# A change to a kernel

A Trainium2 kernel in raw Bass. Each change is traced through the code before it is run; then its result is given, and at the end why.

## The inputs

From the reference program:

~~~python
D_MODEL = 1024
BATCH = 1
SEQ = 512
DEPTH = 2
DEC_BATCH = 8
DEC_SEQ = 4
PAST_LEN = 2048
PAGE_SIZE = 128
HEAD_DIM = 64
EPS = 1e-6
ROPE_THETA = 10000.0
NEG_INF = -1e30
BIG = 1e9
FOX_HEADS = 8
FOX_WIDTH = FOX_HEADS * HEAD_DIM
FOX_QBLOCK = 128
FOX_GATE_BIAS = 4.0
POOL_WINDOWS = (2, 4, 8, 16)
POOL_GROUPS = len(POOL_WINDOWS)
POOL_WIDTH = D_MODEL - FOX_WIDTH
POOL_GROUP_CH = POOL_WIDTH // POOL_GROUPS
POOL_BUF = max(POOL_WINDOWS) - 1
AB_IN = 3 * FOX_WIDTH + FOX_HEADS + POOL_WIDTH
NSA_HEADS = D_MODEL // HEAD_DIM
NSA_KV_HEADS = 4
NSA_KV_WIDTH = NSA_KV_HEADS * HEAD_DIM
NSA_BRANCHES = 3
NSA_IN = NSA_HEADS * HEAD_DIM + 6 * NSA_KV_WIDTH + NSA_BRANCHES * NSA_HEADS
CMP_BLOCK = 32
CMP_STRIDE = 16
CMP_HIDDEN = 256
SEL_BLOCK = 64
SEL_TOPK = 16
WINDOW = 512
NSA_QBLOCK = 32
D_FF = ((8 * D_MODEL + 3 * 256 - 1) // (3 * 256)) * 256
N_AB = (DEPTH + 1) // 2
N_NSA = DEPTH // 2
kernel_name = 'fox_pool_nsa_adaln_decoder_step'
~~~

The reference program's inputs, by name, type and shape:

~~~text
x_prompt: float32 [1, 512, 1024]
x_sample: float32 [8, 4, 1024]
cache_fox_k: float32 [1, 160, 128, 8, 64]
cache_fox_v: float32 [1, 160, 128, 8, 64]
cache_fox_logf: float32 [1, 160, 128, 8]
state_pool: float32 [1, 8, 15, 512]
cache_nsa_kc: float32 [1, 160, 128, 4, 64]
cache_nsa_vc: float32 [1, 160, 128, 4, 64]
cache_nsa_ks: float32 [1, 160, 128, 4, 64]
cache_nsa_vs: float32 [1, 160, 128, 4, 64]
state_nsa_kw: float32 [1, 8, 512, 4, 64]
state_nsa_vw: float32 [1, 8, 512, 4, 64]
page_table: int32 [8, 16]
c_prompt: float32 [1, 1024]
c_sample: float32 [8, 1024]
w_mod: float32 [2, 1024, 6144]
b_mod: float32 [2, 6144]
norm_mix: float32 [2, 1024]
norm_ffn: float32 [2, 1024]
w_up: float32 [2, 1024, 5632]
w_down: float32 [2, 2816, 1024]
ab_w_in: float32 [1, 1024, 2056]
ab_b_fgate: float32 [1, 8]
ab_q_norm: float32 [1, 64]
ab_k_norm: float32 [1, 64]
ab_pool_map: float32 [1, 4, 128, 128]
ab_pool_scale: float32 [1, 512]
ab_w_out: float32 [1, 1024, 1024]
nsa_w_in: float32 [1, 1024, 2608]
nsa_b_gate: float32 [1, 48]
nsa_q_norm: float32 [1, 64]
nsa_k_norm: float32 [1, 3, 64]
nsa_cmp_pos_k: float32 [1, 32, 64]
nsa_cmp_w1_k: float32 [1, 2048, 256]
nsa_cmp_w2_k: float32 [1, 256, 64]
nsa_cmp_pos_v: float32 [1, 32, 64]
nsa_cmp_w1_v: float32 [1, 2048, 256]
nsa_cmp_w2_v: float32 [1, 256, 64]
nsa_w_out: float32 [1, 1024, 1024]
~~~

## The kernel

This version passes the check below. Parts that the changes do not touch are left out, as marked.

~~~python
from contextlib import ExitStack, contextmanager
import numpy as np
import concourse.bass as bass
from concourse import mybir
F32 = mybir.dt.float32
I32 = mybir.dt.int32
U32 = mybir.dt.uint32
F32R = mybir.dt.float32r
ALU = mybir.AluOpType
ACT = mybir.ActivationFunctionType
AX = mybir.AxisListType
ds = bass.ds
P = 128
D = 1024
KD = D // P
TP = 512
NB = 8
TS = 4
NS = NB * TS
NT = TP + NS
HALF = NT // 2
PT_TILES = TP // P
PAST = 2048
PAGE = 128
HD = 64
EPS = 1e-6
NEG = -1e30
BIG = 1e9
TINY = 2.0 ** -126
FH = 8
DFF = 2816
KF = DFF // P
NSA_BR = 3
STRIDE = 16
CPP = PAGE // STRIDE
RUN = 16
NCMP = PAST // STRIDE - 1
NCMP_P = TP // STRIDE - 1
NSEL = PAST // 64 + 1
POOLW = (2, 4, 8, 16)
SCALE = HD ** -0.5
# ... lines 42 to 47 stand in the diff
class Chain:
    def __init__(self, engine, semaphore):
        self.engine, self.semaphore = engine, semaphore
    def __call__(self, instruction):
        instruction.then_inc(self.semaphore, 1)
        self.engine.wait_ge(self.semaphore, 1)
        self.engine.sem_clear(self.semaphore)
class Kernel:
# ... lines 56 to 66 left out
            def sb(name, shape, dt=F32):
                return held.enter_context(nc.sbuf_tensor(f"{name}_{number}", shape, dt))
            def sem(name):
                made.append(held.enter_context(nc.semaphore(f"{name}_{number}")))
                return made[-1]
# ... lines 72 to 77 left out
            def _(pool):
                if drain:
                    pool.dma_reset(range(min(s.num for s in semaphores), max(s.num for s in semaphores) + 1))
                for s in semaphores:
                    pool.sem_clear(s)
    def keep(self, name, shape, dt=F32):
        return self.top.enter_context(self.nc.sbuf_tensor(name, shape, dt))
    def setup(self):
        nc, i = self.nc, self.i
        self.ps = self.top.enter_context(nc.psum_tensor("ps", [P, 8, 512], F32))
        ps = self.ps
# ... lines 89 to 93 left out
        self.ident, self.bd, self.rot, self.after, self.dmask = (part(P) for _ in range(5))
        self.cos, self.sin = part(NT), part(NT)
        self.rcount = part(4 * RUN).rearrange("p (g n) -> p g n", g=4)
        self.ones = part(P)
        self.cmask = part(PT_TILES * NCMP_P).rearrange("p (i c) -> p i c", i=PT_TILES)
        self.cvalid = part(1)
        self.overlap = part(NSEL)
        self.sel8 = part(NS)
        self.pmod = part(1)
        self.VT = self.keep("VT", [P, P])
        self.CT = self.keep("CT", [P, 82])
        self.X = self.keep("X", [P, KD, NT])
        self.H = self.keep("H", [P, KD, NT])
# ... lines 107 to 113 stand in the diff
            XR = sb("XR", [P, 5, D])
            PG, PF = sb("PG", [P, NB], I32), sb("PF", [P, 3, NB])
            vec_in, x_in, c_in, pg_in = sem("vec_in"), sem("x_in"), sem("c_in"), sem("pg_in")
            silu, tr, xev, dc = sem("silu"), sem("tr"), sem("xev"), sem("dc")
            n_vec = 15
            with nc.Block() as block:
                @block.sync
                def _(sp):
                    sp.dma_start(self.pages[:, :], i["page_table"].rearrange("(o b) n -> o (b n)", o=1)).then_inc(vec_in, 16)
                    sp.dma_start(CN[:, :], i["const"][:, 0:CONST]).then_inc(c_in, 16)
# ... lines 124 to 131 left out
                    for n, gain in enumerate(gains):
                        sp.dma_start(R2[76 + n:77 + n, :].rearrange("o (e d) -> o e d", e=2),
                                     gain.unsqueeze(1).to_broadcast([1, 2, HD])).then_inc(vec_in, 16)
# ... lines 135 to 137 left out
                def _(pool):
                    pool.dma_start(PG[:, :], i["page_table_t"].unsqueeze(1).to_broadcast([P // CPP, CPP, NB])).then_inc(pg_in, 16)
                @block.scalar
                def _(act):
                    act.wait_ge(vec_in, 16 * n_vec)
                    nc.scalar.activation(R2[0:72, :], R2[0:72, :], ACT.Silu).then_inc(silu, 1)
                @block.tensor
                def _(pe):
# ... lines 146 to 158 left out
                    nc.tensor.transpose(ps[:, 0, P:P + 82], R2[:, :], self.ident[0:82, 0:82]).then_inc(tr, 1)
                @block.vector
                def _(dve):
                    link = Chain(dve, dc)
                    for k in range(KD):
                        dve.wait_ge(tr, k + 2)
                        nc.vector.tensor_copy(X[:, k, 0:TP], ps[:, 2 + k % 6, :]).then_inc(xev, 1)
# ... lines 166 to 178 left out
    def modulation(self):
        nc, i, ps = self.nc, self.i, self.ps
        SLOTS = 4
        KH = KD // 2
        rounds = 12 // SLOTS
        with self.stage() as (sb, sem):
            W = sb("Wmod", [P, SLOTS, KD, 512])
# ... lines 186 to 268 left out
    def adaln(self, l, which):
        nc, ps, X, H, mod = self.nc, self.ps, self.X, self.H, self.mod
        with self.stage() as (sb, sem):
            V, R, T = sb("V", [P, NT]), sb("R", [P, NT]), sb("T", [P, NT])
# ... lines 273 to 293 left out
                def _(pe):
                    for k in range(KD):
                        pe.wait_ge(sq, k + 1)
                        for n in range(2):
                            last = nc.tensor.matmul(ps[:, n, 0:HALF], self.ones, H[:, k, n * HALF:(n + 1) * HALF],
                                                    start=(k == 0), stop=(k == KD - 1))
                    last.then_inc(ms, 1)
# ... lines 301 to 324 left out
    def linear(self, name, w, K, blocks, x, out=None, residual=None):
        nc, ps = self.nc, self.ps
# ... lines 327 to 340 left out
            dc, x_high, x_cut = sem("dc"), sem("x_high"), sem("x_cut")
# ... lines 342 to 430 left out
        nc, ps, H = self.nc, self.ps, self.H
# ... lines 432 to 449 left out
                    def _(sp):
                        for u in range(2):
                            sp.sem_inc(free[u], 1)
                        with sp.Fori(0, KF) as c:
                            for u in range(2):
                                take(sp, free[u])
                                sp.dma_start(RAW[:, u, :, :], up[:, :, u, ds(c * P, P)]).then_inc(full[u], 16)
# ... lines 457 to 519 left out
        nc, ps, X = self.nc, self.ps, self.X
# ... lines 521 to 536 left out
                def _(dve):
                    for t in range(5):
                        w = P if t < 4 else NS
                        for half in range(2):
                            dve.wait_ge(tr, 2 * t + half + 1)
                            nc.vector.tensor_copy(Y[0:w, t, half * 512:(half + 1) * 512], ps[0:w, (2 * t + half) % 8, :]).then_inc(ev, 1)
                @block.sync
                def _(sp):
                    for t in range(4):
                        sp.wait_ge(ev, 2 * t + 2)
                        sp.dma_start(self.o["y_prompt"][0, t * P:(t + 1) * P, :], Y[:, t, :]).then_inc(st, 16)
                    sp.wait_ge(ev, 10)
                    sp.dma_start(self.o["y_sample"].rearrange("b t d -> (b t) d"), Y[0:NS, 4, :]).then_inc(st, 16)
                    sp.wait_ge(st, 80)
# ... lines 551 to 554 left out
class Mixers(Kernel):
    def head_norm(self, PT, pairs, rope):
        nc, ps = self.nc, self.ps
        with self.stage() as (sb, sem):
            SQ = sb("SQ", [P, 2, 2, NT])
            V, R, T = sb("V", [P, 2, 2, NT]), sb("R", [P, 2, 2, NT]), sb("T", [P, 2, NT])
# ... lines 561 to 627 left out
        nc, ps, o = self.nc, self.ps, self.o
# ... lines 629 to 647 left out
                def _(pe):
                    for u, (t, q) in enumerate(units):
                        w = P if t < 4 else NS
                        if u >= 8:
                            evacuated(pe, u - 7)
                        for k in range(4):
                            last = nc.tensor.transpose(ps[0:w, u % 8, k * P:(k + 1) * P], PT[:, first + 4 * q + k, t * P:t * P + w], self.ident)
                        last.then_inc(tr, 1)
                @block.scalar
                def _(act):
                    copy(act, 0)
                @block.vector
                def _(dve):
                    copy(dve, 1)
# ... lines 662 to 674 left out
        nc, ps, i, H = self.nc, self.ps, self.i, self.H
# ... lines 676 to 685 left out
                def _(sp):
                    sp.dma_start(WF[:, :, :], i["ab_w_in"][:, 2048:2056].rearrange("(k p) n -> p k n", p=P)).then_inc(w_in, 16)
                    sp.dma_start(FB[:, :], i["ab_b_fgate"].rearrange("o (h x) -> (o h) x", x=1)).then_inc(w_in, 16)
                    sp.wait_ge(ev, 1)
                    sp.dma_start(self.o["fox_logf_p"][0, 0].rearrange("(t p) h -> p t h", p=P), LT[:, 0:4, :]).then_inc(st, 16)
                    sp.dma_start(self.o["fox_logf_s"][0].rearrange("b t h -> (b t) h"), LT[0:NS, 4, :]).then_inc(st, 16)
                    sp.wait_ge(st, 32)
                @block.gpsimd
                def _(pool):
                    for b in range(NB):
                        pool.indirect_dma_start(out=G[:, b, :], out_offset=None, in_=i["cache_fox_logf"],
                                                in_offset=bass.IndirectOffsetOnAxis(ap=self.ids[:, 0, b:b + 1], axis=0)).then_inc(past[b], 16)
# ... lines 698 to 713 left out
                def _(act):
                    link = Chain(act, act_c)
                    act.wait_ge(ea, 1)
                    link(nc.scalar.activation(L[:, :], XF[:, :], ACT.Abs))
                    link(nc.scalar.activation(L[:, :], L[:, :], ACT.Exp, scale=-1.0))
                    link(nc.scalar.activation(L[:, :], L[:, :], ACT.Ln, bias=1.0))
                    act.sem_inc(ea, 1)
# ... lines 721 to 755 left out
        nc, ps, i, o, H = self.nc, self.ps, self.i, self.o, self.H
# ... lines 757 to 821 left out
class Attention(Mixers):
    def prompt_chunks(self, sems, bufs, groups, prepare, outs):
        nc, ps = self.nc, self.ps
        P3, PTB, NM, RS, Q = bufs["P3"], bufs["PTB"], bufs["NM"], bufs["RS"], bufs["Q"]
        units = [(g, i) for g in range(len(groups)) for i in range(PT_TILES)]
        N = len(units)
        SB = (0, 1, 2, 6, 7)
        DEPTH = len(SB)
        NORM, TURN, COPY, PV, OUT = 2, 3, 4, 5, 8
# ... lines 831 to 835 left out
        with nc.Block() as block:
# ... lines 837 to 849 left out
                            last = nc.tensor.matmul(ps[:, SB[n % DEPTH], 0:w], self.ones[0:FH, :], G["bias"][:, 0:w], start=False, stop=True)
                        last.then_inc(sems["scores"], 1)
# ... lines 852 to 854 left out
                        pe.wait_ge(sems["probs"], m + 1)
                        if m >= 2:
                            pe.wait_ge(sems["turned_out"], m - 1)
# ... lines 858 to 862 left out
                        last.then_inc(sems["turned"], 1)
# ... lines 864 to 869 left out
                            pe.wait_ge(sems["turned_out"], 4 * (g + 1))
# ... lines 871 to 879 left out
                            last.then_inc(sems["pv"], 1)
            @block.scalar
            def _(act):
                prepare["act"](act)
                per_chunk = len(groups) // len(outs)
                for n in range(N + COPY):
                    if n > OUT and (n - OUT) % (4 * per_chunk) == 0:
                        chunk = (n - OUT) // (4 * per_chunk) - 1
                        act.wait_ge(sems["pv"], per_chunk * (chunk + 1))
                        nc.scalar.copy(outs[chunk], ps[:, 5, :]).then_inc(sems["out"], 1)
                    if n < N:
# ... lines 891 to 894 left out
                            act.wait_ge(sems["turned"], n - DEPTH + 1)
                        nc.scalar.activation(P3[:, n % DEPTH, 0:w], ps[:, SB[n % DEPTH], 0:w], ACT.Exp, bias=NM[:, n:n + 1],
                                             accum_out=RS[:, n:n + 1]).then_inc(sems["exp"], 1)
                    if COPY <= n < N + COPY:
                        m = n - COPY
                        g, i = units[m]
                        act.wait_ge(sems["turned"], m + 1)
                        if i == 0 and g >= 2:
                            act.wait_ge(sems["pv"], g - 1)
                        if dense(g):
                            src = ps[:, 3 + m % 2, 0:(i + 1) * P].rearrange("p (j q) -> p j q", q=P)
                            nc.scalar.copy(PTB[:, g % 2, 0:i + 1, i * P:(i + 1) * P], src).then_inc(sems["turned_out"], 1)
                        else:
                            w = width(g, i)
                            nc.scalar.copy(PTB[0:w, g % 2, 0, i * P:(i + 1) * P], ps[0:w, 3 + m % 2, 0:P]).then_inc(sems["turned_out"], 1)
                act.wait_ge(sems["pv"], len(groups))
                nc.scalar.copy(outs[-1], ps[:, 5, :])
            @block.vector
            def _(dve):
                link = Chain(dve, sems["dc"])
                prepare["dve"](dve)
                for n in range(N + NORM):
                    if n >= NORM:
                        m = n - NORM
                        dve.wait_ge(sems["exp"], m + 1)
                        nc.vector.reciprocal(RS[:, m:m + 1], RS[:, m:m + 1]).then_inc(sems["shares"], 1)
# ... lines 921 to 923 left out
                    w, scores = width(g, i), ps[:, SB[n % DEPTH], :]
                    dve.wait_ge(sems["scores"], n + 1)
# ... lines 926 to 929 left out
                    nc.vector.tensor_reduce(NM[:, n:n + 1], scores[:, 0:w], AX.X, ALU.max, negate=True).then_inc(sems["max"], 1)
            @block.gpsimd
            def _(pool):
                for n, (g, i) in enumerate(units):
# ... lines 934 to 939 left out
                    last.then_inc(sems["probs"], 1)
    PROMPT_SEMS = ("prep_act", "prep_dve", "scores", "max", "exp", "shares", "probs", "turned", "turned_out", "pv", "out", "dc")
    def fox_prompt(self, PT, TOK, NC):
        nc, H = self.nc, self.H
        with self.stage() as (sb, sem):
            sems = {n: sem("fp_" + n) for n in self.PROMPT_SEMS}
            bufs = dict(P3=sb("P3", [P, 5, TP]), PTB=sb("PTB", [P, 2, PT_TILES, TP]), NM=sb("NM", [P, 16]), RS=sb("RS", [P, 16]),
                        Q=sb("Qc", [P, 2, TP]))
            K, V, B = sb("Kc", [P, 2, TP]), sb("Vc", [P, PT_TILES, 2 * P]), sb("Bc", [FH, 4, TP])
            with nc.Fori(0, 2) as c:
                def on_dve(dve):
                    if dve is not None:
                        nc.vector.tensor_copy(bufs["Q"][:, :, :], PT[:, ds(2 * c, 2), 0:TP]).then_inc(sems["prep_dve"], 1)
# ... lines 953 to 956 left out
                def on_act(act):
                    if act is not None:
                        nc.scalar.copy(K[:, :, :], PT[:, ds(4 + 2 * c, 2), 0:TP]).then_inc(sems["prep_act"], 1)
                        nc.scalar.copy(V[:, :, :], TOK[:, 0:4, ds(512 + 2 * P * c, 2 * P)]).then_inc(sems["prep_act"], 1)
                    return 2
                groups = [dict(chunk=u, e=e, keys=K[:, u, :], n_keys=TP, value=lambda j, u=u, e=e: V[:, j, u * P + e * HD:u * P + (e + 1) * HD],
                               bias=B[:, 2 * u + e, :], gate=None, first=True, last=True) for u in range(2) for e in range(2)]
                self.prompt_chunks(sems, bufs, groups, {"dve": on_dve, "act": on_act},
                                   [H[:, ds(2 * c + u, 1), 0:TP].rearrange("p a n -> p (a n)") for u in range(2)])
                self.clear(list(sems.values()), drain=False)
    def gather(self, pool, table, col, where, dst, loaded):
        self.nc.gpsimd.indirect_dma_start(out=dst, out_offset=None, in_=where,
                                          in_offset=bass.IndirectOffsetOnAxis(ap=table[:, col:col + 1], axis=0)).then_inc(loaded, 16)
# ... lines 970 to 1130 stand in the diff
            NC, EP = sb("NC", [FH, NT]), sb("EP", [P, NB, PAGE])
            QN, VN = sb("QN", [P, 8, NS]), sb("VN", [NS, 512])
            with self.stage() as (sb2, _):
                PT = sb2("PT", [P, 16, NT])
                self.forget(NC, EP)
                self.linear("in", self.i["ab_w_in"], KD, 8, self.H, out=PT)
                TOK = sb2("TOK", [P, 5, 1024])
# ... lines 1138 to 1140 left out
                self.fox_prompt(PT, TOK, NC)
                with nc.Block() as block:
                    @block.vector
                    def _(dve):
                        nc.vector.tensor_copy(QN[:, :, :], PT[:, 0:8, TP:NT])
                        nc.vector.tensor_copy(VN[:, :], TOK[0:NS, 4, 512:1024])
            self.fox_decode(QN, VN, NC, EP)
        self.linear("out", self.i["ab_w_out"][0], KD, 4, self.H, residual=(0, 16))
class Trunk(Attention):
    def branch_gates(self, GT, GB):
        nc, ps, i, H = self.nc, self.ps, self.i, self.H
        M = NSA_BR * 16
        with self.stage() as (sb, sem):
            WG, BG = sb("WG", [P, KD, M]), sb("BG", [M, 1])
            G, DGt = sb("G", [M, NT]), sb("DGt", [M, M, NS])
            w_in, pre, ex, g, tr, mm, dc = (sem("bg_" + n) for n in ("w_in", "pre", "ex", "g", "tr", "mm", "dc"))
# ... lines 1157 to 1159 left out
                def _(sp):
                    sp.dma_start(WG[:, :, :], i["nsa_w_in"][:, 2560:2560 + M].rearrange("(k p) n -> p k n", p=P)).then_inc(w_in, 16)
                    sp.dma_start(BG[:, :], i["nsa_b_gate"].rearrange("o (h x) -> (o h) x", x=1)).then_inc(w_in, 16)
# ... lines 1163 to 1180 left out
                def _(act):
                    act.wait_ge(nb, 1)
                    act.wait_ge(pre, 1)
                    nc.scalar.activation(G[:, :].rearrange("p (h n) -> p h n", h=2), ps[0:M, 0:2, 0:HALF], ACT.Exp, bias=BG[:, 0:1],
                                         scale=-1.0).then_inc(ex, 1)
# ... lines 1186 to 1209 left out
            def _(sp):
                for v, n in enumerate("kv"):
                    sp.dma_start(PR[:, v, :], i["nsa_cmp_pos_" + n][0].rearrange("(k t) d -> k (t d)", t=2)).then_inc(w_in, 16)
                    sp.dma_start(W2[:, v, :, :], i["nsa_cmp_w2_" + n][0].rearrange("(m p) d -> p m d", p=P)).then_inc(w_in, 16)
                    sp.dma_start(W1[:, v, :, :], i["nsa_cmp_w1_" + n][0].rearrange("(k p) n -> p k n", p=P)).then_inc(w_in, 16)
                for n in ("nsa_kw", "nsa_vw"):
                    sp.dma_start(o[n + "_s"][0, :, 0:keep].rearrange("b t h d -> b (t h d)"),
                                 i["state_" + n][0, :, TS:512].rearrange("b t h d -> b (t h d)")).then_inc(copied, 16)
    def prepare_compression(self, W1, W2, PB, PR, w_in, copied):
        nc, ps = self.nc, self.ps
        with self.stage() as (sb, sem):
            PC, ROW = sb("PC", [P, 2, 16]), sb("ROW", [1, 2 * 256])
# ... lines 1222 to 1224 left out
                def _(sp):
                    sp.wait_ge(copied, 32)
# ... lines 1227 to 1304 left out
        nc, ps = self.nc, self.ps
# ... lines 1306 to 1320 left out
        nc, ps, n = self.nc, self.ps, TP // STRIDE
# ... lines 1322 to 1327 left out
                def _(sp):
                    for v, name in enumerate(("nsa_kc_p", "nsa_vc_p")):
                        heads = self.o[name][0, 0].rearrange("(c t) g d -> g c t d", t=STRIDE)
                        for g in range(4):
                            sp.dma_start(CH[v][:, g * 1024:(g + 1) * 1024].rearrange("c (t d) -> c t d", t=STRIDE), heads[g]).then_inc(ld[v], 16)
                @block.tensor
                def _(pe):
                    for v in range(2):
                        pe.wait_ge(ld[v], 64)
                        self.cmp_turn(pe, s, c, v, CH[v], n)
                        self.cmp_hidden(pe, s, c, v, n)
                    for v in range(2):
                        self.cmp_out(pe, s, c, v, n)
                @block.scalar
                def _(act):
                    for v in range(2):
                        self.cmp_turned_out(act, s, c, v, n, True)
                    for v in range(2):
                        self.cmp_gelu_act(act, s, c, v, n)
# ... lines 1347 to 1357 left out
    def nsa_prompt(self, PT, TOK, GT, KCP, VCP):
        nc, H = self.nc, self.H
        with self.stage() as (sb, sem):
            sems = {n: sem("np_" + n) for n in self.PROMPT_SEMS}
            bufs = dict(P3=sb("P3", [P, 5, TP]), PTB=sb("PTB", [P, 2, PT_TILES, TP]), NM=sb("NM", [P, 48]), RS=sb("RS", [P, 48]),
                        Q=sb("Qc", [P, 2, TP]))
            K = [sb("Ksel", [P, TP]), sb("Kwin", [P, TP]), sb("Kcmp", [P, NCMP_P])]
            V = [sb("Vsel", [P, PT_TILES, P]), sb("Vwin", [P, PT_TILES, P]), sb("Vcmp", [NCMP_P, 1, P])]
            GS = sb("GS", [P, PT_TILES, 2, 2, NSA_BR])
            with nc.Fori(0, 2) as gp:
                with nc.Block() as block:
                    @block.vector
                    def _(dve):
                        for n in range(2):
                            nc.vector.tensor_copy(K[n][:, :], PT[:, ds(12 + 4 * n + gp, 1), 0:TP].rearrange("p a n -> p (a n)"))
                        nc.vector.tensor_copy(K[2][:, :], KCP[:, ds(gp, 1), :].rearrange("p a n -> p (a n)"))
                    @block.scalar
                    def _(act):
                        for n in range(2):
                            nc.scalar.copy(V[n][:, :, :], TOK[:, 0:4, ds(768 + 512 * n + gp * P, P)])
                        nc.scalar.copy(V[2][:, 0, :], VCP[:, ds(gp * P, P)])
                with nc.Fori(0, 2) as rp:
# ... lines 1380 to 1400 left out
                    self.clear(list(sems.values()), drain=False)
    def nsa_decode(self, W1, W2, PB, QS, KN, VN, GB):
        nc, ps, i, H = self.nc, self.ps, self.i, self.H
        R = 16 * TS
        PAGES = PAST // PAGE
        CHUNKS = PAST // STRIDE
        WT = 512 // P
        vs_rows = i["cache_nsa_vs"][0].rearrange("n (c t) h d -> (n c) (t h d)", t=RUN)
        vw_rows = i["state_nsa_vw"][0].rearrange("b (p t) h d -> b p (t h d)", t=WT)
        with self.stage() as (sb, sem):
# ... lines 1411 to 1415 left out
            QB = sb("QB", [P, 2, R])
            SC, SS, SW = sb("SC", [R, NCMP]), sb("SS", [R, PAST + NS]), sb("SW", [R, 512 + NS])
            NM, RS, GR = sb("NM", [R, NSA_BR]), sb("RS", [R, NSA_BR]), sb("GR", [R, NSA_BR * NB])
            SCT, PI = sb("SCT", [NCMP, R]), sb("PI", [NCMP, 16])
            score, best, left = sb("score", [16, NSEL]), sb("best", [16, 16]), sb("left", [16, 2, NSEL])
# ... lines 1421 to 1423 left out
            O = sb("O", [R, 256])
            IX = sb("IX", [P, 1], U32)
            MASK, WM, SPREAD = sb("MASK", [R, NB, NS]), sb("WM", [R, TS]), sb("SPREAD", [16, R])
            const_in = sem("nd_const")
            c_full, c_free = ([sem(f"nd_{n}{v}") for v in range(2)] for n in ("c_full", "c_free"))
            ks_full, ks_free, kw_full, kw_free, v_free = (sem("nd_" + n) for n in ("ks_full", "ks_free", "kw_full", "kw_free", "v_free"))
            vs_loaded, vw_loaded = sem("nd_vs_loaded"), sem("nd_vw_loaded")
            h_free, h_done = ([sem(f"nd_{n}{m}") for m in range(2)] for n in ("h_free", "h_done"))
            summed, squared, scaled, tanh = (sem("nd_" + n) for n in ("summed", "squared", "scaled", "tanh"))
            hid_ready, kout, kc_ready, vout, vc_ready, queries = (sem("nd_" + n) for n in
                                                                  ("hid_ready", "kout", "kc_ready", "vout", "vc_ready", "queries"))
# ... lines 1435 to 1437 left out
            w_max, w_probs, w_turned, w_out = (sem("nd_" + n) for n in ("w_max", "w_probs", "w_turned", "w_out"))
            s_max, s_probs, s_turned, s_out = (sem("nd_" + n) for n in ("s_max", "s_probs", "s_turned", "s_out"))
            pv, o_ready, o_turned, heads_out, dc, ac, index_ready = (sem("nd_" + n) for n in (
                "pv", "o_ready", "o_turned", "heads_out", "dc", "ac", "index_ready"))
            with nc.Block(no_gpsimd_drain=True) as block:
                @block.sync
                def _(sp):
# ... lines 1445 to 1451 stand in the diff
                        for n in range(PAGES):
                            page = sp.value_load(self.pages[0:1, ds(b * PAGES + n, 1)], min_val=0, max_val=self.n_pages - 1)
                            sp.dma_start(dst[:, n, :], i[cache][ds(page, 1), :, :].rearrange("a p f -> p (a f)")).then_inc(full, 16)
                    with sp.Fori(0, NB) as b:
                        for v, cache in enumerate(("cache_nsa_kc", "cache_nsa_vc")):
                            take(sp, c_free[v])
# ... lines 1458 to 1461 left out
                        sp.dma_start(KW[:, :], i["kw_features"][ds(b, 1), :, :].rearrange("a p f -> p (a f)")).then_inc(kw_full, 16)
                @block.gpsimd
                def _(pool):
                    pool.sem_inc(v_free, 1)
                    with pool.Fori(0, NB) as b:
                        take(pool, v_free)
                        nc.gpsimd.tensor_copy(IX[:, :], self.ids[:, 0, ds(b, 1)]).then_inc(index_ready, 1)
                        take(pool, index_ready)
                        self.gather(pool, IX, 0, vs_rows, VS[:, :], vs_loaded)
                        pool.dma_start(VW[:, :], vw_rows[ds(b, 1), :, :].rearrange("a p f -> p (a f)")).then_inc(vw_loaded, 16)
                @block.tensor
                def _(pe):
# ... lines 1474 to 1483 left out
                    def scores(turn):
# ... lines 1485 to 1587 left out
                    def exponentials(tile, n, ready, then):
                        take(act, ready)
                        nc.scalar.activation(tile, tile, ACT.Exp, bias=NM[:, n:n + 1], accum_out=RS[:, n:n + 1]).then_inc(then, 1)
# ... lines 1591 to 1745 left out
    def nsa_layer(self):
        nc, i, o = self.nc, self.i, self.o
        with self.stage() as (sb, _):
            QS, KN, VN = sb("QS", [P, 8, NS]), sb("KN", [P, 4, NS]), sb("VN", [NS, 512])
            GB = sb("GB", [P, 16, NSA_BR, NS])
            c = dict(W1=sb("W1", [P, 2, 16, 256]), W2=sb("W2", [P, 2, 2, HD]), PB=sb("PB", [P, 2, 2]))
            with self.stage() as (sb2, sem2):
                PT, GT = sb2("PT", [P, 20, NT]), sb2("GT", [P, PT_TILES, 48])
                KCP, VCP = sb2("KCP", [P, 2, NCMP_P]), sb2("VCP", [NCMP_P, 256])
                PR = sb2("PR", [16, 2, P])
# ... lines 1756 to 1766 left out
                    def _(dve):
                        nc.vector.tensor_copy(QS[:, :, :], PT[:, 0:8, TP:NT])
                        nc.vector.tensor_copy(KN[:, 0:2, :], PT[:, 12:14, TP:NT])
                        nc.vector.tensor_copy(KN[:, 2:4, :], PT[:, 16:18, TP:NT])
                        nc.vector.tensor_copy(VN[:, 0:256], TOK[0:NS, 4, 768:1024])
                        nc.vector.tensor_copy(VN[:, 256:512], TOK[0:NS, 4, 1280:1536])
# ... lines 1773 to 1792 left out
def constants():
# ... lines 1794 to 1802 left out
    half = HD // 2
# ... lines 1804 to 1809 left out
    cvalid = (p >= 31).astype(np.float32)[:, None]
    row = np.arange(P)
    c, j = np.arange(P)[:, None] * STRIDE, np.arange(NSEL)[None, :] * 64
    overlap = (c < j + 64) & (c + 31 >= j)
    sel8 = (p[:, None] == np.arange(NS)[None, :] // TS)
    r = np.arange(FH * TS)
    sel = (p[:, None, None] // FH == np.arange(PAST // PAGE)[None, :, None]) & (p[:, None, None] % FH == r[None, None, :] // TS)
    new = np.arange(NS)
    rowmask = np.where((new[None, None, :] // TS == np.arange(NB)[None, :, None]) & (new[None, None, :] % TS <= row[:, None, None] % TS), 0.0, NEG)
    wm = np.where(np.arange(TS)[None, :] > row[:, None] % TS, 0.0, NEG)
    spread = p[:, None] == (np.arange(64) // 16 * TS + np.arange(64) % TS)[None, :]
# ... lines 1821 to 1827 stand in the diff
    _OUTS += [(f"fox_k_{_g}", (1, _b, _t, 8, 64)), (f"fox_v_{_g}", (1, _b, _t, 8, 64)), (f"fox_logf_{_g}", (1, _b, _t, 8)),
              (f"pool_{_g}", (1, _b, 15, 512))]
    _OUTS += [(f"nsa_{_n}_{_g}", (1, _b, _t, 4, 64)) for _n in ("kc", "vc", "ks", "vs")]
    _OUTS += [(f"nsa_{_n}_{_g}", (1, _b, 512, 4, 64)) for _n in ("kw", "vw")]
def lay_out(a):
    for n in ("cache_nsa_kc", "cache_nsa_vc"):
        c = a[n][0].reshape(-1, CPP, STRIDE // 2, 2, 4, HD)
        a[n] = np.ascontiguousarray(c.transpose(0, 3, 5, 2, 4, 1).reshape(-1, P, 256))
    k = a["cache_nsa_ks"][0].reshape(-1, PAGE, 2, 2, HD)
    a["cache_nsa_ks"] = np.ascontiguousarray(k.transpose(0, 3, 4, 2, 1).reshape(-1, P, 256))
    k = a["state_nsa_kw"][0].reshape(NB, 512, 2, 2, HD)
# ... lines 1839 to 1845 stand in the diff
    w = a["nsa_w_in"][0]
    q = w[:, :D].reshape(D, 2, 2, 4, HD).transpose(0, 1, 3, 2, 4).reshape(D, D)
    a["nsa_w_in"] = np.concatenate([q, w[:, D:]], axis=1)
    a["nsa_w_out"] = np.ascontiguousarray(a["nsa_w_out"][0].reshape(2, 2, 4, HD, D).transpose(0, 2, 1, 3, 4).reshape(D, D))
def build(nc, arrays):
    ins = {n: nc.dram_tensor("in_" + n, list(a.shape), mybir.dt.from_np(a.dtype), kind="ExternalInput").ap() for n, a in arrays.items()}
# ... lines 1852 to 1863 left out
~~~

## The check

Each version is built for the chip and then run in the instruction-level simulator with its race detector on. The run must end, and the outputs must be finite and agree with the reference within bounds. A version can fail by a data race, a semaphore race, a deadlock, NaN or inf, wrong values, a read of memory that it has not written, or a refusal by the build. The simulator fills memory that was never written with NaN and refuses most reads of bytes that still belong to an earlier tile.

## Change 1, to the kernel above

~~~diff
--- before.py
+++ after.py
@@ -42,6 +42,7 @@
 GELU_C = 0.7978845608028654
 SLOT = 4096
 CONST = 6 * P + 2 * NT + 4 * RUN + PT_TILES * NCMP_P + 1 + NSEL + NS + 1
+SAME_AT = CONST + PAST // PAGE * FH * TS + NB * NS + TS + 16 * TS
 def take(engine, semaphore, value=1):
     engine.wait_ge(semaphore, value)
     engine.sem_clear(semaphore)
@@ -107,7 +108,7 @@
         self.mod = self.keep("mod", [P, 2, 48, 9])
         self.ids = self.keep("ids", [P, 3, NB], U32)
         self.pages = self.keep("pages", [1, NB * PAST // PAGE], I32)
-        self.n_pages = i["cache_fox_k"].shape[0]
+        self.n_pages = i["cache_fox_kv"].shape[0]
         X, VT, CT, CN = self.X, self.VT, self.CT, self.CN
         with self.stage() as (sb, sem):
             R1, R2 = sb("R1", [P, P]), sb("R2", [82, P])
@@ -970,161 +971,148 @@
     def fox_decode(self, QN, VN, NC, EP):
         nc, ps, i, H = self.nc, self.ps, self.i, self.H
         R = FH * TS
-        half = RUN // 2
         PAGES = PAST // PAGE
-        v_rows = i["cache_fox_v"][0].rearrange("n (c t) h d -> (n c) (t h d)", t=half)
+        QUARTERS = 4
+        PER = PAGES // QUARTERS
+        S_BANK, NEW, TURN, TURN_NEW, OUT, HEADS, STATS = (0, 1), 2, 3, 4, 5, 6, 7
         with self.stage() as (sb, sem):
-            K = sb("K", [P, 2, PAGES, 512])
-            V = [[sb(f"V{s}{h}", [P, SLOT]) for h in range(2)] for s in range(2)]
-            QBA, QB = sb("QBA", [P, NB, 4 * R]), sb("QB", [P, 2, 4 * R])
-            PR = sb("PR", [R, PAST + NS])
-            SN, NM, RS, RR = sb("SN", [R, NS]), sb("NM", [R, 3]), sb("RS", [R, 2, 2]), sb("RR", [R, 2])
-            PTT, PTN = sb("PTT", [P, RUN * R]), sb("PTN", [NS, R])
-            O = sb("O", [R, 512])
-            IX = sb("IX", [P, 4], U32)
-            SEL, MASK = sb("SEL", [P, PAGES, R]), sb("MASK", [R, NB, NS])
+            KV = sb("KV", [P, 2, PAGES, 1024])
+            QBA = sb("QBA", [P, NB, 4 * R])
+            PR, PN = sb("PR", [P, 512]), sb("PN", [R, NS])
+            SN, NM, RS = sb("SN", [R, NS]), sb("NM", [P, 3]), sb("RS", [P, 2])
+            PTT, PTN = sb("PTT", [P, 512]), sb("PTN", [NS, R])
+            LEAST, ROW, W = sb("LEAST", [1, R]), sb("ROW", [1, P]), sb("W", [P, 3])
+            O = sb("O", [P, 512])
+            SEL, MASK, SAME = sb("SEL", [P, PAGES, R]), sb("MASK", [R, NB, NS]), sb("SAME", [P, P])
             const_in = sem("fd_const")
-            k_full, k_free = ([sem(f"fd_{n}{s}") for s in range(2)] for n in ("k_full", "k_free"))
-            v_loaded = [[sem(f"fd_v_loaded{s}{h}") for h in range(2)] for s in range(2)]
-            v_free = [sem(f"fd_v_free{s}") for s in range(2)]
+            kv_full = [sem(f"fd_kv_full{s}") for s in range(2)]
+            kv_free = [sem(f"fd_kv_free{s}") for s in range(2)]
             queries, scores, maxima, probs = (sem("fd_" + n) for n in ("queries", "scores", "maxima", "probs"))
-            turned, turned_out, pv, o_out, o_turned = (sem("fd_" + n) for n in ("turned", "turned_out", "pv", "o_out", "o_turned"))
-            heads_out, dc, index_ready = sem("fd_heads_out"), sem("fd_dc"), sem("fd_index")
+            turned, turned_out, pv, o_out, o_turned, heads_out = (sem("fd_" + n) for n in (
+                "turned", "turned_out", "pv", "o_out", "o_turned", "heads_out"))
+            m_turned, row_ready, row_exp, spread, weighed, summed, dc = (sem("fd_" + n) for n in (
+                "m_turned", "row_ready", "row_exp", "spread", "weighed", "summed", "dc"))
             with nc.Block(no_gpsimd_drain=True) as block:
                 @block.sync
                 def _(sp):
-                    sp.dma_start(SEL[:, :, :].rearrange("p n r -> p (n r)"), i["const"][:, CONST:CONST + PAGES * R]).then_inc(const_in, 16)
-                    sp.dma_start(MASK[:, :, :].rearrange("p b n -> p (b n)"), i["const"][0:R, CONST + PAGES * R:CONST + PAGES * R + NB * NS]).then_inc(const_in, 16)
-                    for s in range(2):
-                        sp.sem_inc(k_free[s], 1)
+                    at = CONST + PAGES * R
+                    sp.dma_start(SEL[:, :, :].rearrange("p n r -> p (n r)"), i["const"][:, CONST:at]).then_inc(const_in, 16)
+                    sp.dma_start(MASK[:, :, :].rearrange("p b n -> p (b n)"), i["const"][0:R, at:at + NB * NS]).then_inc(const_in, 16)
+                    sp.dma_start(SAME[:, :], i["const"][:, SAME_AT:SAME_AT + P]).then_inc(const_in, 16)
                     with sp.Fori(0, NB // 2) as j:
                         for s in range(2):
-                            take(sp, k_free[s])
+                            take(sp, kv_free[s])
                             for n in range(PAGES):
                                 page = sp.value_load(self.pages[0:1, ds(2 * j * PAGES + s * PAGES + n, 1)], min_val=0, max_val=self.n_pages - 1)
-                                sp.dma_start(K[:, s, n, :], i["cache_fox_k"][ds(page, 1), :, :].rearrange("a p f -> p (a f)")).then_inc(k_full[s], 16)
-                @block.gpsimd
-                def _(pool):
-                    for s in range(2):
-                        pool.sem_inc(v_free[s], 1)
-                    with pool.Fori(0, NB // 2) as j:
-                        for s in range(2):
-                            take(pool, v_free[s])
-                            for h in range(2):
-                                col = 2 * s + h
-                                nc.gpsimd.tensor_copy(IX[:, col:col + 1], self.ids[:, 1 + h, ds(2 * j + s, 1)]).then_inc(index_ready, 1)
-                                take(pool, index_ready)
-                                self.gather(pool, IX, col, v_rows, V[s][h][:, :], v_loaded[s][h])
+                                sp.dma_start(KV[:, s, n, :], i["cache_fox_kv"][ds(page, 1), :, :].rearrange("a p f -> p (a f)")).then_inc(kv_full[s], 16)
                 @block.tensor
                 def _(pe):
-                    def score(b, s):
-                        take(pe, queries)
-                        take(pe, k_full[s], 16 * PAGES)
-                        nc.tensor.matmul(ps[0:R, 4, 0:NS], self.sel8[0:FH, :], NC[:, TP:NT], start=True, stop=False)
+                    pe.wait_ge(const_in, 48)
+                    pe.wait_ge(queries, 1)
+                    for b in range(NB):
+                        s = b % 2
+                        pe.wait_ge(kv_full[s], 16 * PAGES * (b // 2 + 1))
+                        if b >= 2:
+                            pe.wait_ge(probs, b - 1)
+                        nc.tensor.matmul(ps[0:R, NEW, 0:NS], self.sel8[0:FH, :], NC[:, TP:NT], start=True, stop=False)
                         for hp in range(4):
-                            nc.tensor.matmul(ps[0:R, 4, 0:NS], QB[:, s, hp * R:(hp + 1) * R], QN[:, 4 + hp, :], start=False, stop=(hp == 3))
+                            nc.tensor.matmul(ps[0:R, NEW, 0:NS], QBA[:, b, hp * R:(hp + 1) * R], QN[:, 4 + hp, :], start=False, stop=(hp == 3))
                         for hp in range(4):
-                            for bank in range(4):
-                                last = nc.tensor.matmul(ps[0:R, bank, :], QB[:, s, hp * R:(hp + 1) * R], K[:, s, 4 * bank:4 * bank + 4, hp * P:(hp + 1) * P],
-                                                        start=(hp == 0), stop=(hp == 3), skip_group_check=True)
-                            for n in range(PAGES if hp == 0 else 0):
-                                nc.tensor.matmul(ps[0:R, n // 4, (n % 4) * P:(n % 4 + 1) * P], SEL[:, n, :],
-                                                 EP[:, ds(b, 1), :].rearrange("p a t -> p (a t)"), start=False, stop=False, skip_group_check=True)
+                            for a in range(QUARTERS):
+                                last = nc.tensor.matmul(ps[a * R:(a + 1) * R, S_BANK[s], :], QBA[:, b, hp * R:(hp + 1) * R],
+                                                        KV[:, s, PER * a:PER * (a + 1), hp * P:(hp + 1) * P], start=(hp == 0), stop=(hp == 3),
+                                                        skip_group_check=True)
+                            for n in range(PER if hp == 0 else 0):
+                                for a in range(QUARTERS):
+                                    nc.tensor.matmul(ps[a * R:(a + 1) * R, S_BANK[s], n * P:(n + 1) * P], SEL[:, PER * a + n, :], EP[:, b, :],
+                                                     start=False, stop=False, skip_group_check=True)
                         last.then_inc(scores, 1)
-                    def turn():
-                        take(pe, probs)
-                        for t in range(RUN):
-                            tokens = PR[:, 0:PAST].rearrange("r (c t) -> r t c", t=RUN)[:, t, :]
-                            nc.tensor.transpose(ps[:, 5, t * R:(t + 1) * R], tokens, self.ident[0:R, 0:R])
-                        nc.tensor.transpose(ps[0:NS, 7, 0:R], PR[:, PAST:PAST + NS], self.ident[0:R, 0:R]).then_inc(turned, 1)
-                    def values(s, loads):
-                        take(pe, turned_out)
-                        take(pe, heads_out)
-                        for h in range(2):
-                            pe.wait_ge(v_loaded[s][h], loads)
-                            for t in range(half * h, half * (h + 1)):
-                                nc.tensor.matmul(ps[0:R, 6, :], PTT[:, t * R:(t + 1) * R], V[s][h][:, (t % half) * 512:(t % half + 1) * 512],
-                                                 start=(t == 0), stop=False)
-                        nc.tensor.matmul(ps[0:R, 6, :], PTN[:, :], VN[:, :], start=False, stop=True).then_inc(pv, 1)
-                        take(pe, o_out)
+                        pe.wait_ge(maxima, b + 1)
+                        nc.tensor.transpose(ps[0:1, STATS, 0:P], NM[:, 2:3], self.ident).then_inc(m_turned, 1)
+                        pe.wait_ge(probs, b + 1)
+                        for n in range(PER):
+                            nc.tensor.transpose(ps[:, TURN, n * P:(n + 1) * P], PR[:, n * P:(n + 1) * P], self.ident)
+                        nc.tensor.transpose(ps[0:NS, TURN_NEW, 0:R], PN[:, :], self.ident[0:R, 0:R]).then_inc(turned, 1)
+                        pe.wait_ge(row_exp, b + 1)
+                        nc.tensor.matmul(ps[:, STATS, 128:129], ROW[:, :], self.ones[0:1, 0:1], start=True, stop=True).then_inc(spread, 1)
+                        pe.wait_ge(turned_out, b + 1)
+                        for n in range(PER):
+                            for a in range(QUARTERS):
+                                nc.tensor.matmul(ps[a * R:(a + 1) * R, OUT, :], PTT[:, n * P + a * R:n * P + (a + 1) * R],
+                                                 KV[:, s, PER * a + n, 512:1024], start=(n == 0), stop=(n == PER - 1 and a > 0), skip_group_check=True)
+                        nc.tensor.matmul(ps[0:R, OUT, :], PTN[:, :], VN[:, :], start=False, stop=True, skip_group_check=True).then_inc(pv, 1)
+                        pe.wait_ge(weighed, b + 1)
+                        nc.tensor.matmul(ps[:, STATS, 129:130], SAME[:, :], W[:, 1:2], start=True, stop=True).then_inc(summed, 1)
+                        pe.wait_ge(o_out, b + 1)
+                        if b:
+                            pe.wait_ge(heads_out, b)
                         for hp in range(4):
-                            last = nc.tensor.transpose(ps[:, 6, hp * R:(hp + 1) * R], O[:, hp * P:(hp + 1) * P], self.ident[0:R, 0:R])
+                            last = nc.tensor.matmul(ps[:, HEADS, hp * R:(hp + 1) * R], O[:, hp * P:(hp + 1) * P], SAME[:, 0:R], start=True, stop=True)
                         last.then_inc(o_turned, 1)
-                    pe.wait_ge(const_in, 32)
-                    score(0, 0)
-                    with pe.Fori(0, NB // 2 - 1) as j:
-                        for s in range(2):
-                            turn()
-                            score(2 * j + s + 1, 1 - s)
-                            values(s, j * 16 + 16)
-                    turn()
-                    score(NB - 1, 1)
-                    values(0, 16 * NB // 2)
-                    turn()
-                    values(1, 16 * NB // 2)
                 @block.scalar
                 def _(act):
-                    def exponentials(s):
-                        take(act, maxima)
-                        nc.scalar.activation(PR[:, 0:PAST].rearrange("r (a n) -> r a n", a=4), ps[0:R, 0:4, :], ACT.Exp, bias=NM[:, 2:3],
-                                             accum_out=RS[:, s, 0:1])
-                        nc.scalar.activation(PR[:, PAST:PAST + NS], SN[:, :], ACT.Exp, bias=NM[:, 2:3], accum_out=RS[:, s, 1:2]).then_inc(probs, 1)
-                    def turned_copy():
-                        take(act, turned)
-                        nc.scalar.copy(PTT[:, :], ps[:, 5, :])
-                        nc.scalar.copy(PTN[:, :], ps[0:NS, 7, 0:R]).then_inc(turned_out, 1)
-                    exponentials(0)
-                    with act.Fori(0, NB // 2 - 1) as j:
-                        for s in range(2):
-                            turned_copy()
-                            exponentials(1 - s)
-                    turned_copy()
-                    exponentials(1)
-                    turned_copy()
+                    for b in range(NB):
+                        act.wait_ge(maxima, b + 1)
+                        if b:
+                            act.wait_ge(turned, b)
+                        nc.scalar.activation(PR[:, :], ps[:, S_BANK[b % 2], :], ACT.Exp, bias=NM[:, 2:3], accum_out=RS[:, 0:1])
+                        nc.scalar.activation(PN[:, :], SN[:, :], ACT.Exp, bias=NM[0:R, 2:3], accum_out=RS[0:R, 1:2]).then_inc(probs, 1)
+                        act.wait_ge(row_ready, b + 1)
+                        nc.scalar.activation(ROW[:, :], ROW[:, :], ACT.Exp).then_inc(row_exp, 1)
+                        act.wait_ge(turned, b + 1)
+                        if b:
+                            act.wait_ge(pv, b)
+                        nc.scalar.copy(PTT[:, :], ps[:, TURN, :])
+                        nc.scalar.copy(PTN[:, :], ps[0:NS, TURN_NEW, 0:R]).then_inc(turned_out, 1)
                 @block.vector
                 def _(dve):
                     link = Chain(dve, dc)
-                    def place_queries(b, s):
-                        nc.vector.tensor_copy(QB[:, s, :], QBA[:, ds(b, 1), :].rearrange("p a n -> p (a n)")).then_inc(queries, 1)
-                    def maximum(b, s, more):
-                        take(dve, scores)
-                        dve.sem_inc(k_free[s], 1)
-                        link(nc.vector.tensor_tensor(SN[:, :], ps[0:R, 4, 0:NS], MASK[:, ds(b, 1), :].rearrange("p a n -> p (a n)"), ALU.add))
-                        nc.vector.tensor_reduce(NM[:, 0:1], ps[0:R, 0:4, :], AX.XY, ALU.max)
-                        link(nc.vector.tensor_reduce(NM[:, 1:2], SN[:, :], AX.X, ALU.max))
-                        link(nc.vector.tensor_reduce(NM[:, 2:3], NM[:, 0:2], AX.X, ALU.max, negate=True))
-                        dve.sem_inc(maxima, 1)
-                        if more:
-                            place_queries(b + 1, 1 - s)
-                    def output(b, s):
-                        take(dve, pv)
-                        dve.sem_inc(v_free[s], 1)
-                        link(nc.vector.tensor_tensor(RR[:, 0:1], RS[:, s, 0:1], RS[:, s, 1:2], ALU.add))
-                        link(nc.vector.reciprocal(RR[:, 1:2], RR[:, 0:1]))
-                        nc.vector.tensor_scalar(O[:, :], ps[0:R, 6, :], RR[:, 1:2], None, ALU.mult).then_inc(o_out, 1)
-                        take(dve, o_turned)
-                        heads = ps[:, 6, 0:4 * (R + 2 * TS)].rearrange("p (c x) -> p c x", c=4)
-                        for e in range(2):
-                            rr = slice(e * HD, (e + 1) * HD)
-                            last = nc.vector.tensor_copy(H[rr, 0:4, ds(TP + b * TS, TS)], heads[rr, :, e * TS:(e + 1) * TS])
-                        last.then_inc(heads_out, 1)
-                    dve.sem_inc(heads_out, 1)
-                    link(nc.vector.memset(QBA[:, :, :], 0.0))
+                    for s in range(2):
+                        dve.sem_inc(kv_free[s], 1)
+                    nc.vector.memset(QBA[:, :, :], 0.0)
+                    nc.vector.memset(RS[:, :], 0.0)
+                    link(nc.vector.memset(NM[:, :], NEG))
                     for hp in range(4):
                         for e in range(2):
                             rr, col = slice(e * HD, (e + 1) * HD), hp * R + (2 * hp + e) * TS
                             last = nc.vector.tensor_copy(QBA[rr, :, col:col + TS], QN[rr, hp, :].rearrange("p (b q) -> p b q", b=NB))
                     link(last)
-                    place_queries(0, 0)
-                    dve.wait_ge(const_in, 32)
-                    maximum(0, 0, True)
-                    with dve.Fori(0, NB // 2 - 1) as j:
-                        for s in range(2):
-                            maximum(2 * j + s + 1, 1 - s, True)
-                            output(2 * j + s, s)
-                    maximum(NB - 1, 1, False)
-                    output(NB - 2, 0)
-                    output(NB - 1, 1)
+                    dve.sem_inc(queries, 1)
+                    dve.wait_ge(const_in, 48)
+                    for b in range(NB):
+                        dve.wait_ge(scores, b + 1)
+                        if b:
+                            dve.wait_ge(row_exp, b)
+                        link(nc.vector.tensor_tensor(SN[:, :], ps[0:R, NEW, 0:NS], MASK[:, b, :], ALU.add))
+                        nc.vector.tensor_reduce(NM[0:R, 1:2], SN[:, :], AX.X, ALU.max)
+                        link(nc.vector.tensor_reduce(NM[:, 0:1], ps[:, S_BANK[b % 2], :], AX.X, ALU.max))
+                        link(nc.vector.tensor_reduce(NM[:, 2:3], NM[:, 0:2], AX.X, ALU.max, negate=True))
+                        dve.sem_inc(maxima, 1)
+                        dve.wait_ge(m_turned, b + 1)
+                        quarters = ps[0:1, STATS, 0:P].rearrange("p (a r) -> p a r", a=QUARTERS)
+                        link(nc.vector.tensor_reduce(LEAST[:, :], quarters.rearrange("p a r -> p r a"), AX.X, ALU.min))
+                        link(nc.vector.tensor_tensor(ROW[:, :].rearrange("p (a r) -> p a r", a=QUARTERS),
+                                                     LEAST[:, :].unsqueeze(1).to_broadcast([1, QUARTERS, R]), quarters, ALU.subtract))
+                        dve.sem_inc(row_ready, 1)
+                        dve.wait_ge(spread, b + 1)
+                        dve.wait_ge(probs, b + 1)
+                        link(nc.vector.tensor_tensor(W[:, 0:1], RS[:, 0:1], RS[:, 1:2], ALU.add))
+                        link(nc.vector.tensor_tensor(W[:, 1:2], W[:, 0:1], ps[:, STATS, 128:129], ALU.mult))
+                        dve.sem_inc(weighed, 1)
+                        link(nc.vector.tensor_copy(W[:, 2:3], ps[:, STATS, 128:129]))
+                        dve.wait_ge(summed, b + 1)
+                        link(nc.vector.reciprocal(W[:, 0:1], ps[:, STATS, 129:130]))
+                        link(nc.vector.tensor_tensor(W[:, 2:3], W[:, 2:3], W[:, 0:1], ALU.mult))
+                        dve.wait_ge(pv, b + 1)
+                        if b + 2 < NB:
+                            dve.sem_inc(kv_free[b % 2], 1)
+                        nc.vector.tensor_scalar(O[:, :], ps[:, OUT, :], W[:, 2:3], None, ALU.mult).then_inc(o_out, 1)
+                        dve.wait_ge(o_turned, b + 1)
+                        heads = ps[:, HEADS, 0:4 * (R + 2 * TS)].rearrange("p (c x) -> p c x", c=4)
+                        for e in range(2):
+                            rr = slice(e * HD, (e + 1) * HD)
+                            last = nc.vector.tensor_copy(H[rr, 0:4, TP + b * TS:TP + (b + 1) * TS], heads[rr, :, e * TS:(e + 1) * TS])
+                        last.then_inc(heads_out, 1)
     def fox_layer(self):
         nc = self.nc
         with self.stage() as (sb, _):
@@ -1445,7 +1433,7 @@
                     at = CONST + PAGES * FH * TS
                     sp.dma_start(MASK[:, :, :].rearrange("p b n -> p (b n)"), i["const"][0:R, at:at + NB * NS]).then_inc(const_in, 16)
                     sp.dma_start(WM[:, :], i["const"][0:R, at + NB * NS:at + NB * NS + TS]).then_inc(const_in, 16)
-                    sp.dma_start(SPREAD[:, :], i["const"][0:16, at + NB * NS + TS:]).then_inc(const_in, 16)
+                    sp.dma_start(SPREAD[:, :], i["const"][0:16, at + NB * NS + TS:SAME_AT]).then_inc(const_in, 16)
                     for s in c_free + [ks_free, kw_free]:
                         sp.sem_inc(s, 1)
                     def pages(b, cache, dst, full):
@@ -1821,7 +1809,7 @@
     parts = [np.eye(P), same_head, rot, (p[:, None] > p[None, :]) & (p[:, None] % FH == p[None, :] % FH), np.where(p[None, :] <= p[:, None], 0.0, NEG),
              np.cos(ang), np.sin(ang), np.broadcast_to(count.reshape(1, -1), (P, 4 * RUN)), np.ones((P, P)),
              cmask, cvalid, overlap, sel8, (p % CPP)[:, None],
-             sel, rowmask, wm, spread]
+             sel, rowmask, wm, spread, p[:, None] % (FH * TS) == p[None, :] % (FH * TS)]
     return np.concatenate([np.asarray(x, np.float32).reshape(P, -1) for x in parts], axis=1)
 _OUTS = [("y_prompt", (1, TP, D)), ("y_sample", (NB, TS, D))]
 for _g, _b, _t in (("p", 1, TP), ("s", NB, TS)):
@@ -1839,7 +1827,9 @@
     a["kw_features"] = np.ascontiguousarray(k.transpose(0, 3, 4, 2, 1).reshape(NB, P, 1024))
     a["page_table_t"] = np.ascontiguousarray(a["page_table"].T)
     k = a["cache_fox_k"][0]
-    a["cache_fox_k"] = np.ascontiguousarray(k.reshape(-1, PAGE, 4, 2, HD).transpose(0, 3, 4, 2, 1).reshape(-1, P, 512))
+    k = k.reshape(-1, PAGE, 4, 2, HD).transpose(0, 3, 4, 2, 1).reshape(-1, P, 512)
+    del a["cache_fox_k"]
+    a["cache_fox_kv"] = np.concatenate([k, a.pop("cache_fox_v")[0].reshape(-1, PAGE, 512)], axis=2)
     a["cache_fox_logf"] = np.ascontiguousarray(a["cache_fox_logf"][0].transpose(0, 2, 1).reshape(-1, PAGE))
     w = a["ab_w_in"][0]
     a["ab_w_in"] = np.concatenate([w[:, :1536], w[:, 1544:], w[:, 1536:1544]], axis=1)
~~~

### Trace

1. Hunks in order.
- `SAME_AT`: new offset into `const`.
- `n_pages` now read from `cache_fox_kv`.
- `fox_decode` rewritten. New or resized buffers: `KV` [P,2,16,1024], `PR`, `PN`, `NM` [P,3], `RS` [P,2], `LEAST`, `ROW`, `W`, `O` [P,512], `SAME`. Banks: scores 0/1, NEW 2, TURN 3, TURN_NEW 4, OUT 5, HEADS 6, STATS 7. The gpsimd block is removed, and `v_free`, `v_loaded`, `index_ready` go with it. PE, ACT and DVE are unrolled over b with counting waits. SP keeps `Fori` and `take(sp, kv_free[s])`.
- `SPREAD` slice now ends at `SAME_AT`.
- `constants()` gains a [P,P] part, p%32 equality.
- `lay_out` joins K and V into `cache_fox_kv`, 1024 wide.

2. Constants. After CONST come sel 16·32=512, rowmask 8·32=256, wm 4, spread 64. `SAME_AT` = CONST+512+256+4+64, so `SPREAD` keeps 64 columns, matching [16, R=64]. Three DMAs give `const_in` 48, the value PE and DVE wait for.

3. Space. `KV` is 2·16·1024·4 = 131072 B per partition. The old K (65536) plus four V tiles (4·16384 = 65536) made 131072. `PR` shrinks from 8320 to 2048 B, `QB` goes, `SAME` and `ROW` add 512 B each. The total falls.

4. `kv_free`. DVE increments each once at the start, then after `pv` b+1 while b+2<8, that is b=0..5: four increments per slot against four takes. Can an increment land between SP's wait and its clear? The increment at b=0 needs `pv`≥1, which needs `kv_full[0]`≥256, from DMAs issued after the clear. Ordered. `kv_full[s]` is waited at 256, 512, 768, 1024. Loads for b+2 start only after `pv` b+1, so each value has one meaning, and all K and V reads of slot s precede the reload.

5. Deadlock? Trip b: PE `scores` → DVE `maxima` → PE `m_turned`; ACT exps → `probs` → PE `turned`; DVE `row_ready` → ACT `row_exp` → PE `spread`; ACT copies → `turned_out` → `pv`. DVE `weighed` needs only `spread` and `probs`. Then PE `summed` → DVE `o_out` → `o_turned` → `heads_out`. No cycle at b=0, 3 or 7.

6. First reads. `NM[32:128, 1]` holds the memset NEG, and `RS[32:128, 1]` the memset 0; neither is rewritten. The three memsets precede `link(memset NM)` on DVE's FIFO queue. `ps[:, HEADS, 0:160]` is viewed, but the elements read are c·40+e·4..+3, at most 127, all written. For c=hp that is hp·32+(2hp+e)·4, the right rows.

7. PSUM flags. Each score quarter a writes partitions 32a..32a+31, one quadrant, with `start=(hp == 0)`. The Trainium skill, "PSUM — Partial Sum Buffer", states that groups in different quadrants of one bank are independent, and that a start clears bits but not data. OUT is built the same way, and `PTN` adds onto quadrant 0. In STATS the `summed` start clears bits only, so column 128 keeps its value. Page order: PTT column n·P+a·R holds page 4a+n, paired with `KV[:, s, PER * a + n, 512:1024]`. Output starts 0/32/64/96 are legal column tiles.

8. Arithmetic. `NM[:, 2]` = −m per quarter, `LEAST` = −M, `ROW` = exp(−M+m). W1 = sum·factor; `SAME` totals over the four quarters; O is scaled by factor/total; `SAME[:, 0:R]` folds the quarters while turning. The values are right.

9. Reuse across trips.
- NEW: PE writes trip b after `o_out` b, which follows DVE's linked read of trip b−1.
- `SN`, `NM`: DVE waits `row_exp` b, posted by an ACT instruction behind the two exps. PE's transpose of `NM` was waited through `m_turned`.
- `RS`: ACT rewrites after `maxima` b+1, behind DVE's linked W0 read.
- `ROW`: DVE rewrites after `spread` b.
- `PR`, `PN`: `turned` b. `PTT`: `pv` b.
- OUT: PE waited `o_out` b. `O`: DVE waited `o_turned` b. HEADS: `heads_out` b.
- TURN: PE waited `turned_out` b.
Each has its wait.

10. Score bank, ACT against DVE. ACT's exp waits `maxima`, posted after the linked reduces. DVE meanwhile reads STATS, a different bank. No overlap there.

11. STATS bank, first uses. The `m_turned` transpose of trip b follows PE's `o_out` b wait, so DVE's earlier STATS reads are done. DVE reads `quarters` in two linked ops, then `row_ready` → `row_exp` → the `spread` matmul. Ordered.

12. STATS bank after `weighed`. DVE runs:
`link(... W[:, 1:2], W[:, 0:1], ps[:, STATS, 128:129] ...)`,
`dve.sem_inc(weighed, 1)`,
`link(nc.vector.tensor_copy(W[:, 2:3], ps[:, STATS, 128:129]))`.
PE runs `pe.wait_ge(weighed, b + 1)` and then `nc.tensor.matmul(ps[:, STATS, 129:130], SAME[:, :], W[:, 1:2], ...)`.
Is the copy ordered against that matmul? `weighed` is posted before the copy is issued. The copy's completion goes only to `dc`, which PE never waits on. DVE waits `summed` only after the copy. PE's other waits in the trip before the matmul do not cover it: `turned_out`, `row_exp` and `probs` come from ACT, `kv_full` from SP's loads, and DVE posts `maxima` before the copy. So at b=0 a DVE read of bank 7 column 128 and a PE write of bank 7 column 129, both on partitions 0–127, have no order in either direction. The same skill page states that a TensorE write and a VectorE read on one bank and quadrant collide even at disjoint columns, and that guarding must be by bank, not address. The matmul's start also clears the written-bits of the whole bank, column 128 included. In time, PE may still be busy with the 17 OUT matmuls, but no semaphore enforces that gap.

13. Remaining places. After `summed`, the reciprocal reads column 129 in order. `tensor_tensor` for `ROW` has one PSUM input and one SBUF input, which is legal. The unlinked `NM[0:R, 1:2]` reduce sits ahead of a linked op before its reader, the shape of the old code's pair, and the link wait separates it from the third reduce. `W[:, 0:1]` is rewritten while PE reads only `W[:, 1:2]`, already finished at `summed`. Whether lines left out still name `cache_fox_k` or `cache_fox_v` cannot be seen.

14. Weighing. Counts, space, first reads and arithmetic close. The one open fault is step 12: the copy of `ps[:, STATS, 128:129]` placed after `dve.sem_inc(weighed, 1)` is unordered against PE's write into bank 7, on every trip from b=0. The missing order is structural, present on every schedule. The forecast is a PSUM bank conflict reported as a data race; a pass would need the detector to compare addresses only.

Verdict before the run: it fails with a data race (chance of passing: 24 in 100).

### Result

The version failed with a data race.

~~~text
PsumBankConflict: PSUM bank conflict (core 0): PE WRITE(ps) and the earlier DVE READ(ps) both use PSUM bank 7, partitions 0-31, and nothing orders them: the earlier instruction is DVE instruction #357 and engine PE is only synchronized with DVE instructions through #356.
Prior Instruction I-4164 : DVE TensorCopy out=[dt.float32@W_12_set+2:[[3, 128], [1, 1]]] in=[dt.float32@ps_set+3712:[[4096, 128], [1, 1]]]  update:S[fd_dc_12]++1
Current Instruction I-3504 :  PE Matmult wait:S[fd_weighed_12]>=1 out=[dt.float32@ps_set+3713:[[4096, 128], [1, 1]]] in=[dt.float32@W_12_set+1:[[3, 128], [1, 1]], dt.float32@SAME_12_set:[[128, 128], [1, 128]]] start_tensor_calc=True stop_tensor_calc=True tile_size=(128, 128) tile_position=(0, 0)  update:S[fd_summed_12]++1
~~~

## Trying a fix

Step 12 found it: the unordered DVE read is the `TensorCopy` of bank 7 column 128 (#357), the PE write is the `Matmult` into column 129 behind `fd_weighed_12`, which vouches only through #356. `dve.sem_inc(weighed, 1)` must follow the linked copy; `W[:, 1:2]` is finished by then too.

~~~diff
--- before.py
+++ after.py
@@ -1099,6 +1099,6 @@
                         link(nc.vector.tensor_tensor(W[:, 0:1], RS[:, 0:1], RS[:, 1:2], ALU.add))
                         link(nc.vector.tensor_tensor(W[:, 1:2], W[:, 0:1], ps[:, STATS, 128:129], ALU.mult))
+                        link(nc.vector.tensor_copy(W[:, 2:3], ps[:, STATS, 128:129]))
                         dve.sem_inc(weighed, 1)
-                        link(nc.vector.tensor_copy(W[:, 2:3], ps[:, STATS, 128:129]))
                         dve.wait_ge(summed, b + 1)
                         link(nc.vector.reciprocal(W[:, 0:1], ps[:, STATS, 129:130]))
~~~

The link waits for the copy before `weighed` is posted, so both DVE reads of column 128 precede the `summed` matmul and its start on every trip. The copy needs only `spread`, already waited, so no cycle arises; counts and space stay the same. The other STATS reads are linked before `row_ready` or before `o_out`. What remains is a fault later in the run that the first stop hid, such as wrong values or a left-out line naming a removed input. Chance of passing: 90 in 100.

The patched version passed the check.

The run confirms that posting `weighed` after the linked copy closes the conflict and that no hidden fault in the rewritten `fox_decode` fails the simulator check; the patched version was not run on a chip. The patch cures the fault and keeps the change whole. It gives up one overlap: the copy can no longer run beside the `summed` matmul.

## Why change 1 failed

The Trainium skill, "PSUM — Partial Sum Buffer", supplies the rule: a TensorE write and a VectorE read on one bank and quadrant collide even at disjoint columns, so guarding goes by bank. Before the change no STATS bank existed. The sums stayed in SBUF (`RS`, `RR`), and in bank 6 `take(pe, o_out)` held the head transposes until DVE had read the output.

A chip would be harmed too whenever the two overlap in time: the same page gives status 1004 and, for the reader, mostly wrong data. Whether they overlap on a given execute depends on when PE finishes its 17 OUT matmuls (not run).

The trace in hindsight. Step 12 decided it, by asking which DVE reads `weighed` covers and by guarding the bank instead of the columns. Step 6 miscounts: only two memsets (`QBA` and `RS`) precede `link(nc.vector.memset(NM[:, :], NEG))`, which is itself the third; its conclusion on first reads holds. Step 13 could not see whether left-out lines still name `cache_fox_k` or `cache_fox_v`; the patched version touches no such line and passes, so that doubt is settled. The first result settles step 14's doubt: the detector compares banks, not addresses alone.

To carry over. When a change packs several small results into different columns of one PSUM bank, list every VectorE or ScalarE access, read or write, to the quadrants of that bank that a matmul writes. Check that each one either completes before the increment that releases the matmul or waits for the matmul to complete. A read issued after that `sem_inc` and before any wait on the matmul is unordered even though its columns differ, unless another of PE's waits before the matmul covers it.
